# A change to a kernel

A Trainium2 kernel in Tile. Each change is traced through the code before it is run; then its result is given, and at the end why.

## The inputs

From the reference program:

~~~python
D_MODEL = 1024
BATCH = 1
SEQ = 4096
DEPTH = 1
CHUNK = 64
D_MIX = D_MODEL
SB_WIDTH = D_MIX // 2
SB_HEADS = 8
SB_HEAD_DIM = SB_WIDTH // SB_HEADS
SB_QBLOCK = 128
ML_WIDTH = D_MIX - SB_WIDTH
ML_HEADS = 4
ML_HEAD_DIM = ML_WIDTH // ML_HEADS
CONV_K = 4
N_IN = 4 * SB_WIDTH + 5 * ML_WIDTH + 2 * ML_HEADS
EPS = 1e-6
GATE_SCALE = 0.1
kernel_name = "hymba_stickbreaking_mlstm_block"
_drawn_inputs = setup_inputs
def setup_inputs(seed: int = 0) -> dict:
    key = jax.random.key(seed)
    ks = jax.random.split(key, 12)
    x = jax.random.normal(ks[0], (BATCH, SEQ, D_MODEL), jnp.float32)
    norm_g = 1.0 + 0.01 * jax.random.normal(ks[1], (DEPTH, D_MODEL), jnp.float32)
    col_scale = jnp.concatenate([jnp.ones((N_IN - 2 * ML_HEADS,), jnp.float32),
                                 jnp.full((2 * ML_HEADS,), GATE_SCALE, jnp.float32)])
    w_in = jax.random.normal(ks[2], (DEPTH, D_MODEL, N_IN), jnp.float32) * (D_MODEL ** -0.5) * col_scale
    b_igate = 0.1 * jax.random.normal(ks[3], (DEPTH, ML_HEADS), jnp.float32)
    b_fgate = (jnp.linspace(3.0, 6.0, ML_HEADS, dtype=jnp.float32)[None, :]
               + 0.01 * jax.random.normal(ks[4], (DEPTH, ML_HEADS), jnp.float32))
    conv_w = jax.random.normal(ks[5], (DEPTH, CONV_K, 2 * ML_WIDTH), jnp.float32) * (CONV_K ** -0.5)
    conv_b = 0.01 * jax.random.normal(ks[6], (DEPTH, 2 * ML_WIDTH), jnp.float32)
    head_norm_g = 1.0 + 0.01 * jax.random.normal(ks[7], (DEPTH, ML_WIDTH), jnp.float32)
    w_out = jax.random.normal(ks[8], (DEPTH, D_MIX, D_MODEL), jnp.float32) * (D_MIX ** -0.5)
    final_norm_g = 1.0 + 0.01 * jax.random.normal(ks[9], (D_MODEL,), jnp.float32)
    return {"x": x, "norm_g": norm_g, "w_in": w_in, "b_igate": b_igate, "b_fgate": b_fgate,
            "conv_w": conv_w, "conv_b": conv_b, "head_norm_g": head_norm_g,
            "w_out": w_out, "final_norm_g": final_norm_g}
def setup_inputs(seed=0):
    import zlib
    import numpy as np
    out = dict(_drawn_inputs(seed))
    spreads = {}
    factors = {'norm_g': 6.009,
     'b_igate': 200.0,
     'conv_b': 27.427,
     'head_norm_g': 200.0,
     'final_norm_g': 185.208}
    for name, (base, spread) in spreads.items():
        noise = np.random.default_rng([zlib.crc32(name.encode()), seed]).standard_normal(out[name].shape)
        drawn = base * np.exp(spread * noise) if base else spread * noise
        out[name] = __import__('jax').numpy.asarray(drawn.astype(out[name].dtype))
    for name, factor in factors.items():
        out[name] = (out[name] * factor).astype(out[name].dtype)
    return out
~~~

## The kernel

This version passes the check below. Parts that the changes do not touch are left out, as marked.

~~~python
from collections import defaultdict
from contextlib import ExitStack
import concourse.bass as bass
import concourse.tile as tile
from concourse import mybir
from concourse._compat import with_exitstack
from concourse.masks import make_identity
F32 = mybir.dt.float32
F32R = mybir.dt.float32r
F16 = mybir.dt.float16
I32 = mybir.dt.int32
AF = mybir.ActivationFunctionType
ALU = mybir.AluOpType
AX = mybir.AxisListType
PSUM = bass.MemoryType.PSUM
DRAM = bass.MemoryType.DRAM
SEQ = 4096
DM = 1024
NT = SEQ // 128
NB = SEQ // 512
KT = DM // 128
EPS = 1e-6
SU = 256.0
W_TOP = 8192.0
SB_H = 8
SB_D = 64
ML_H = 4
C_SBQ, C_SBK, C_SBV, C_SBZ = 0, 512, 1024, 1536
C_MQ, C_MK, C_MV, C_MO, C_MZ, C_G = 2048, 2560, 3072, 3584, 4096, 4608
T_SLOTS = 12
# ... lines 31 to 35 left out
S_QKV = 2.0 ** -16
S_A = 2.0 ** 15
@with_exitstack
def hymba_kernel(ctx: ExitStack, tc: tile.TileContext, x, norm_g, w_in, b_ig, b_fg, conv_w,
# ... lines 40 to 43 left out
    win_k = win.rearrange("(k p) c -> p k c", p=128)
# ... lines 45 to 58 left out
def dense_pass(ctx, tc, x2, norm_g, win_k, wout_k, fn_g, out2, scr_u, scr_m, dram):
    nc = tc.nc
    V, G, A, PE, SP = nc.vector, nc.gpsimd, nc.scalar, nc.tensor, nc.sync
# ... lines 62 to 65 left out
    pl = ctx.enter_context(tc.tile_pool(name="dp", bufs=1))
    pp = ctx.enter_context(tc.tile_pool(name="dpp", bufs=1, space=PSUM))
    idf = pl.tile([128, 128], F32, name="d_idf")
# ... lines 69 to 74 left out
    SP.dma_start(out=ng, in_=norm_g[0].rearrange("(k p) -> k p", p=128))
    gp = pp.tile([128, KT], F32, name="d_gp")
    PE.transpose(gp, ng, idf[0:KT, 0:KT])
    gk = pl.tile([128, KT], F32, name="d_gk")
    V.tensor_scalar(out=gk, in0=gp, scalar1=1.0 / SU, scalar2=None, op0=ALU.mult)
# ... lines 80 to 84 left out
    pv = pp.tile([128, 4, SB_D], F32, name="d_pv")
# ... lines 86 to 108 left out
    G.iota(kpos, pattern=[[1, 512]], base=0, channel_multiplier=0, allow_small_or_imprecise_dtypes=True)
    qp0 = pl.tile([128, 1], F32, name="d_qp0")
    G.iota(qp0, pattern=[[0, 1]], base=0, channel_multiplier=1, allow_small_or_imprecise_dtypes=True)
# ... lines 112 to 125 left out
    with tc.For_i(0, SB_H // 2, 1) as pair:
        for odd in range(2):
# ... lines 128 to 130 left out
            with tc.For_i(0, NT, 1) as qb:
# ... lines 132 to 135 left out
                for kb in range(NB - 1, -1, -1):
# ... lines 137 to 149 left out
                    for i in range(4):
                        PE.transpose(tps[:, i, :], ss[:, i * 128:(i + 1) * 128], idf)
                    V.tensor_copy(out=aT, in_=tps)
                    for i in range(4):
                        PE.matmul(ops, vv[:, 4 * kb + i, :], aT[:, i, :], start=(kb == NB - 1 and i == 0),
                                  stop=(kb == 0 and i == 3))
                V.tensor_tensor(out=zT, in0=ops, in1=zT, op=ALU.mult)
                SP.dma_start(out=scr_m[bass.ds(qb, 1), odd * 64:odd * 64 + 64, bass.ds(pair, 1), :]
# ... lines 158 to 160 left out
    SP.dma_start(out=wo, in_=wout_k)
    fg = pl.tile([128, DM], F32, name="d_fg")
    SP.dma_start(out=fg, in_=fn_g.partition_broadcast(128))
# ... lines 164 to 168 left out
    with tc.For_i(0, NT, 1) as i:
        SP.dma_start(out=mt, in_=scr_m[bass.ds(i, 1)].rearrange("a p k t -> p (a k) t"))
        SP.dma_start(out=xt, in_=x2[bass.ds(i * 128, 128), :])
        for half in range(2):
            cs = slice(half * 512, (half + 1) * 512)
            for k in range(KT):
                PE.matmul(hps, mt[:, k, :], wo[:, k, cs], start=(k == 0), stop=(k == KT - 1))
            V.tensor_tensor(out=xt[:, cs], in0=hps, in1=xt[:, cs], op=ALU.add)
        A.activation(out=jk, in_=xt, func=AF.Square, accum_out=s1)
        G.tensor_scalar(out=s1, in0=s1, scalar1=1.0 / DM, scalar2=EPS, op0=ALU.mult, op1=ALU.add)
        G.tensor_tensor(out=s1, in0=s1, in1=mh, op=ALU.pow)
        V.scalar_tensor_tensor(out=xt, in0=xt, scalar=s1, in1=fg, op0=ALU.mult, op1=ALU.mult)
        SP.dma_start(out=out2[bass.ds(i * 128, 128), :], in_=xt)
@with_exitstack
def main_pass(ctx, tc, x2, norm_g, win, win_k, b_ig, b_fg, conv_w, conv_b, hn_g, wout_k, fn_g,
              out2, scr_u, scr_m, scr_M, scr_E, flag):
    nc = tc.nc
    V, G, A, PE, SP = nc.vector, nc.gpsimd, nc.scalar, nc.tensor, nc.sync
    const = ctx.enter_context(tc.tile_pool(name="const", bufs=1))
    wp = ctx.enter_context(tc.tile_pool(name="wp", bufs=1))
    up = ctx.enter_context(tc.tile_pool(name="up", bufs=1))
    st = ctx.enter_context(tc.tile_pool(name="st", bufs=5))
    ph = ctx.enter_context(tc.tile_pool(name="ph", bufs=1))
    sm = ctx.enter_context(tc.tile_pool(name="sm", bufs=2))
    pp = ctx.enter_context(tc.tile_pool(name="pp", bufs=1, space=PSUM))
    def ps_tile(tag, shape):
        nb = {"pj": 2, "zu": 3, "at": 1, "o": 2}[tag]
        return pp.tile(shape, F32, tag=tag, name="ps_" + tag, bufs=nb)
    PH = {"kl0": (2560, 1), "kl1": (2560, 1), "v": (2112, 5), "z": (2048, 4), "yx": (2048, 1),
          "bP": (2048, 2), "sA": (2048, 4), "ATh": (2048, 2), "ATl": (2048, 2), "O": (2048, 1),
          "c": (2600, 2), "zml": (2048, 2), "zc": (2048, 1)}
    def ph_tile(tag, shape, dt=F32):
        return ph.tile(shape, dt, tag=tag, name=tag, bufs=PH[tag][1])
    acts = defaultdict(list)
    def at(g, phase=None, fn=None):
        if phase is None:
            g, phase = g
        acts[g, phase].append(fn)
    def run(g, phase):
        for fn in acts.pop((g, phase), []):
# ... lines 209 to 214 stand in the diff
    mhalf = const.tile([128, 4], F32, name="mhalf")
    acc = const.tile([128, 2], F32, name="acc")
    accT = const.tile([2, 1], F32, name="accT")
    GR = const.tile([128, NT, 8], F32, name="GR")
    COLS = const.tile([128, NT, 3, 4], F32, name="COLS")
    R = const.tile([128, 512], F32, name="R")
    mp = const.tile([4, NT + 1], F32, name="mp")
    halo = const.tile([128, 8, 3], F32, name="halo")
    D1 = const.tile([128, 512], F32, name="D1")
    def split(h, l, src, eng_l=None):
        A.activation(out=h, in_=src, func=AF.Copy)
        (eng_l or V).tensor_tensor(out=l, in0=src, in1=h.bitcast(F32), op=ALU.subtract)
    def stage():
        return st.tile([128, DM], F32, tag="st", name="st")
    sc_next = [0]
    class Prep:
        def __init__(self, sid, pieces=None):
            self.sid, self.pieces = sid, pieces
        def top(self):
            m = sm.tile([128, 24], F32, tag="wm", name="wm")
            n = 0
            for r, _, _, _ in self.pieces:
                V.tensor_reduce(out=m[:, n:n + r.shape[1]], in_=r, op=ALU.max, axis=AX.X, apply_absolute_value=True)
                n += r.shape[1]
            mk = m[:, 0:n].rearrange("p (a k) -> p a k", k=KT)
            V.tensor_tensor(out=mk, in0=mk, in1=CT[:, 64:72].unsqueeze(1).to_broadcast([128, n // KT, KT]), op=ALU.mult)
            mx = sm.tile([128, 1], F32, tag="wx", name="wx")
            V.tensor_reduce(out=mx, in_=m[:, 0:n], op=ALU.max, axis=AX.X, apply_absolute_value=True)
            self.mb = sm.tile([128, 128], F32, tag="wmb", name="wmb")
            V.tensor_copy(out=self.mb, in_=mx[:, 0:1].to_broadcast([128, 128]))
        def scale(self):
            ps = ps_tile("zu", [128, 128])
            PE.transpose(ps, self.mb, idf)
            mx = sm.tile([128, 1], F32, tag="wx", name="wx")
            V.tensor_reduce(out=mx, in_=ps, op=ALU.max, axis=AX.X)
            V.tensor_scalar(out=mx, in0=mx, scalar1=1e-30, scalar2=1.0 / W_TOP, op0=ALU.max, op1=ALU.mult)
            V.reciprocal(out=SC[:, self.sid, 0:1], in_=mx)
            V.tensor_scalar(out=SC[:, self.sid, 1:2], in0=mx, scalar1=1.0 / SU, scalar2=None, op0=ALU.mult)
            self.gs = sm.tile([128, KT], F32, tag="wgs", name="wgs")
            V.tensor_scalar(out=self.gs, in0=CT[:, 64:72], scalar1=SC[:, self.sid, 0:1], scalar2=None, op0=ALU.mult)
        def split(self, engines):
            for (r, k0, h, l), e in zip(self.pieces, engines):
                self.mult(r, k0, e)
                A.activation(out=h, in_=r, func=AF.Copy)
                e.tensor_tensor(out=l, in0=r, in1=h, op=ALU.subtract)
        def mult(self, r, k0, e):
            kk, c = r.shape[1], r.shape[2]
            e.tensor_tensor(out=r, in0=r, in1=self.gs[:, k0:k0 + kk].unsqueeze(2).to_broadcast([128, kk, c]), op=ALU.mult)
        def mults(self):
            for r, k0, _, _ in self.pieces:
                self.mult(r, k0, G)
        def highs(self, dsts):
            self.pieces = [(r, k0) + tuple(d()) for (r, k0, _, _), d in zip(self.pieces, dsts)]
            for r, _, h, _ in self.pieces:
                A.activation(out=h, in_=r, func=AF.Copy)
        def lows(self):
            for r, _, h, l in self.pieces:
                G.tensor_tensor(out=l, in0=r, in1=h, op=ALU.subtract)
# ... lines 273 to 275 left out
    def inv(sid):
        return SC[:, sid, 1:2]
    def wt_tile():
        return wp.tile([128, 2, KT, 128], F16, tag="wT", name="wT", bufs=T_SLOTS)
    def wn_tile(tag):
        n = {"wna": 264, "wnb": 256}[tag]
        return wp.tile([128, 2, KT, n], F16, tag=tag, name=tag, bufs=2 if tag == "wna" else 1)
# ... lines 283 to 285 left out
        SP.dma_start(out=r, in_=rawap)
# ... lines 287 to 305 left out
    us = {}
    ub = {}
    def u_of(p):
        B, i = divmod(p, 4)
        if B not in ub:
            ub.pop(B - 2, None)
            ub[B] = up.tile([128, 4, 2, KT, 128], F16, tag="U", name="U", bufs=2)
        return ub[B][:, i]
    def u_load(p):
        SP.dma_start(out=u_of(p), in_=scr_u[p % NT])
    def u_split(p, eng_l=None):
        src = us.pop(p).rearrange("p (k t) -> p k t", k=KT)
        u = u_of(p)
        A.activation(out=u[:, 0], in_=src, func=AF.Copy)
        (eng_l or V).tensor_tensor(out=u[:, 1], in0=src, in1=u[:, 0], op=ALU.subtract)
# ... lines 321 to 323 left out
        SP.dma_start(out=t, in_=x2[p * 128:(p + 1) * 128, :])
    rnorm = {}
    def u_stats(p):
        t = us[p]
        ss = rnorm[p] = sm.tile([128, 1], F32, tag="ss", name="ss")
        ss2 = sm.tile([128, 2], F32, tag="ss2", name="ss2")
        for half in range(2):
            A.activation(out=ph_tile("yx", [128, 512]), in_=t[:, half * 512:(half + 1) * 512], func=AF.Square, scale=DM ** -0.5 / SU,
                         accum_out=ss2[:, half:half + 1])
        G.tensor_scalar(out=ss, in0=ss2[:, 0:1], scalar1=ss2[:, 1:2], scalar2=EPS / SU ** 2, op0=ALU.add, op1=ALU.add)
        G.tensor_tensor(out=ss, in0=ss, in1=mhalf[:, 0:1], op=ALU.pow)
    def u_scale(p):
        t = us[p]
        V.tensor_scalar(out=t, in0=t, scalar1=rnorm.pop(p), scalar2=None, op0=ALU.mult)
# ... lines 338 to 341 left out
        V.tensor_reduce(out=one, in_=idf.rearrange("p (a j) -> p j a", a=4), op=ALU.add, axis=AX.X)
# ... lines 343 to 345 left out
    def x_grid(p):
        t = us[p] = stage()
        src = x2[p * 128:(p + 1) * 128, :].rearrange("(b j) (k a i) -> a j k b i", b=4, a=4, i=32)
# ... lines 349 to 359 left out
        G.tensor_copy(out=sq[:, 0, :], in_=ss4)
        G.tensor_tensor(out=sq[:, 1, :], in0=ss4, in1=sq[:, 0, :].bitcast(F32), op=ALU.subtract)
    def grid_sum(p):
        ps = ps_tile("zu", [128, 2, 4])
# ... lines 364 to 366 left out
        V.tensor_reduce(out=r4, in_=ps.rearrange("p e b -> p b e"), op=ALU.add, axis=AX.X)
        G.tensor_scalar(out=r4, in0=r4, scalar1=EPS / SU ** 2, scalar2=None, op0=ALU.add)
        G.tensor_tensor(out=r4, in0=r4, in1=mhalf, op=ALU.pow)
    gz = {}
    def grid_scale(p):
        r4 = gq4.pop(p)
        t = us[p].rearrange("p (k b i) -> p k b i", k=KT, b=4)
        for h in range(2):
            z = gz[p, h] = ph_tile("zml", [128, KT, 2, 32])
# ... lines 376 to 378 left out
    def grid_T(p):
        t = us[p].rearrange("p (k b i) -> p k b i", k=KT, b=4)
        for h in range(2):
            V.transpose(out=t[:, :, 2 * h:2 * h + 2, :], in_=gz.pop((p, h)))
    def u_T(p, half):
        t, u = us[p], u_of(p)
        ks = slice(4 * half, 4 * half + 4)
        ps = ps_tile("zu", [128, 4, 128])
        for k in range(4):
            c = (4 * half + k) * 128
            PE.transpose(ps[:, k, :], t[:, c:c + 128], idf)
        A.activation(out=u[:, 0, ks, :], in_=ps, func=AF.Copy)
        V.tensor_tensor(out=u[:, 1, ks, :], in0=ps, in1=u[:, 0, ks, :], op=ALU.subtract)
        if half:
            us.pop(p)
    def u_store(p):
        SP.dma_start(out=scr_u[p], in_=u_of(p))
    def t_quantum(g, wt, B, finish):
        run(g, "pre")
        ps = ps_tile("pj", [128, 512])
        p3 = ps.rearrange("p (i t) -> p i t", i=4)
        u = ub[B]
        for k in range(KT):
            for i, (a, b) in enumerate(((0, 0), (0, 1), (1, 0))):
                PE.matmul(p3, wt[:, a, k, :], u[:, :, b, k, :], start=(k == 0 and i == 0), stop=(k == KT - 1 and i == 2))
            if k == 3:
                run(g, "mid")
        finish(ps)
        run(g, "post")
    def n_mm(ps, p, w, c0, n, first, last, passes=None):
        u = u_of(p)
        ops = ((0, 0), (1, 0), (0, 1))
        order = [(i, k) for i in passes for k in range(KT)] if passes else [(i, k) for k in range(KT) for i in range(3)]
        for j, (i, k) in enumerate(order):
            a, b = ops[i]
            PE.matmul(ps[:, c0:c0 + n], u[:, a, k, :], w[:, b, k, 0:n],
                      start=first and j == 0, stop=last and j == len(order) - 1)
    def sb_nat(sw, Q, i):
        ps = ps_tile("pj", [128, 512])
        n_mm(ps, 4 * Q + i, WN[sw], 0, 264 if sw == 0 else 256, True, True)
        fin_v(sw, 4 * Q + i, ps)
    qs = kh = None
    kl = [None, None]
    vt = {}
    zs = {}
    ust = {}
    def sb_alloc():
        nonlocal qs, kh
        qs = wp.tile([128, 4, 512], F16, tag="wnb", name="qs")
        kh = wp.tile([128, 4, 640], F16, tag="kh", name="kh")
        for i in range(2):
            kl[i] = ph_tile(f"kl{i}", [128, 2, 640], F16)
            V.memset(kl[i][64:128, 0, :], 0.0)
            V.memset(kl[i][0:64, 1, :], 0.0)
    def sb_zero(pair):
        V.memset(kh[:, 2 * pair:2 * pair + 2, 0:128], 0.0)
        V.memset(kl[pair][:, :, 0:128], 0.0)
    def sb_scales(s):
        for pair in range(2):
            q, k, z = (inv(WTS[s, f"{n}{pair}"]) for n in "qkz")
            for j, f in enumerate((1.0, -1.0)):
                V.tensor_scalar(out=SX[:, s, pair, j:j + 1], in0=q, scalar1=f * SB_D ** -0.5 / S_QKV ** 2, scalar2=k,
                                op0=ALU.mult, op1=ALU.mult)
            V.tensor_scalar(out=SX[:, s, pair, 2:3], in0=z, scalar1=1.0 / (S_QKV * S_A), scalar2=inv(WNS[s]),
                            op0=ALU.mult, op1=ALU.mult)
    def sb_carry(pair):
        G.tensor_copy(out=kh[:, 2 * pair:2 * pair + 2, 0:128], in_=kh[:, 2 * pair:2 * pair + 2, 512:640])
        G.tensor_copy(out=kl[pair][:, :, 0:128], in_=kl[pair][:, :, 512:640])
    def fin_z(sid, key, tag):
        def f(ps):
            t = ph_tile(tag, [128, 512])
            A.activation(out=t, in_=ps, func=AF.Sigmoid, scale=inv(sid))
            if key[0] == "sb":
                c = ph_tile("zc", [128, 512])
                A.activation(out=c, in_=ps, func=AF.Copy, scale=SX[:, key[1] // NB, key[2], 2:3])
                G.tensor_tensor(out=t, in0=c, in1=t, op=ALU.mult)
            else:
                V.scalar_tensor_tensor(out=t, in0=ps, scalar=inv(sid), in1=t, op0=ALU.mult, op1=ALU.mult)
            zs[key] = t
        return f
    def fin_q(pair):
        def f(ps):
            a, b = 2 * pair, 2 * pair + 1
            lo, hi = slice(0, 64), slice(64, 128)
            A.activation(out=qs[lo, a, :], in_=ps[lo], func=AF.Copy, scale=S_QKV)
            A.activation(out=qs[hi, b, :], in_=ps[hi], func=AF.Copy, scale=S_QKV)
            for d, e, h in ((hi, lo, a), (lo, hi, b)):
                V.scalar_tensor_tensor(out=qs[d, h, :], in0=ps[e], scalar=S_QKV, in1=qs[e, h, :],
                                       op0=ALU.mult, op1=ALU.subtract)
        return f
    def fin_k(pair):
        def f(ps):
            a, b = 2 * pair, 2 * pair + 1
            lo, hi = slice(0, 64), slice(64, 128)
            for d, e, h in ((lo, lo, a), (hi, hi, b), (hi, lo, a), (lo, hi, b)):
                A.activation(out=kh[d, h, 128:640], in_=ps[e], func=AF.Copy, scale=S_QKV)
            for e, odd, h in ((lo, 0, a), (hi, 1, b)):
# ... lines 476 to 490 stand in the diff
        z = ps_tile("zu", [128, 2, 256])
        for j in range(2):
            c = (2 * half + j) * 128
            PE.matmul(z[:, j, :], qs[:, head, c:c + 128], kh[:, head, c:c + 256], start=True, stop=False)
            PE.matmul(z[:, j, :], qs[:, head, c:c + 128], kl[pair][:, odd, c:c + 256], start=False, stop=True)
        b = ph_tile("bP", [128, 2, 256])
        sg = ph_tile("sA", [128, 2, 256])
        A.activation(out=b, in_=z, func=AF.Sigmoid, scale=SX[:, s, pair, 1:2])
        A.activation(out=sg, in_=z, func=AF.Sigmoid, scale=SX[:, s, pair, 0:1])
        for t, fill in ((b, 1.0), (sg, 0.0)):
            G.affine_select(out=t[:, :, 128:256], in_=t[:, :, 128:256], pattern=[[0, 2], [-1, 128]], base=0,
                            channel_multiplier=1, compare_op=ALU.is_gt, fill=fill)
        ust[B, u] = (b, sg)
    def s1b(B, u):
        b, sg = ust[B, u]
        half = u % 2
        bf = b.rearrange("p j t -> p (j t)")[:, ::-1]
        V.tensor_tensor_scan(out=bf, data0=bf, data1=D1[:, ::-1], initial=1.0, op0=ALU.mult, op1=ALU.max)
        G.tensor_tensor(out=sg[:, :, 0:255], in0=sg[:, :, 0:255], in1=b[:, :, 1:256], op=ALU.mult)
        if not (B % NB == 0 and half == 0):
            G.tensor_tensor(out=acc, in0=acc, in1=b[:, :, 0], op=ALU.add)
        ust[B, u] = (b, sg)
    lastd = {}
    def s2(B, u):
        sg = ust[B, u][1]
        prev = lastd.pop("d", None)
        lastd["d"] = sg
        ps = ps_tile("at", [128, 4, 128])
        for i in range(4):
            if i == 0 and prev is None:
                continue
            src = prev[:, 1, 128:256] if i == 0 else sg[:, (i - 1) // 2, ((i - 1) % 2) * 128:((i - 1) % 2) * 128 + 128]
            PE.transpose(ps[:, i, :], src, idf)
        i = 0 if prev is not None else 1
        h = ph_tile("ATh", [128, 4, 128], F16)
        l = ph_tile("ATl", [128, 4, 128], F16)
        A.activation(out=h[:, i:, :], in_=ps[:, i:, :], func=AF.Copy, scale=S_A)
        V.scalar_tensor_tensor(out=l[:, i:, :], in0=ps[:, i:, :], scalar=S_A, in1=h[:, i:, :], op0=ALU.mult, op1=ALU.subtract)
        ust[B, u] = (h, l)
    otile = {}
    def av(s, head, blocks, first=False):
        o = otile[head]
        for (p, q, t, n) in blocks:
            if p < s * NT:
                continue
            q0 = q * 128
            PE.matmul(o[:, q0:q0 + 128 * n], vt[p][:, head, :], t, start=first, stop=False, skip_group_check=True)
            first = False
    def s3(s, B, u):
        head, half = divmod(u, 2)
        hl = ust[B, u]
        if half == 0:
            s3_end(s, B if head else B - 1, (head - 1) % 4, [t[:, 0:1, :] for t in hl])
        else:
# ... lines 545 to 547 left out
            ust.pop((B, u))
    def s3b(s, B, u):
        head, half = divmod(u, 2)
        if half == 0:
            hl = ust.pop((B, u))
            otile[head] = ps_tile("o", [128, 512])
            p0 = 4 * B
            n = 0 if p0 - 1 < s * NT else 1
            av(s, head, [(p0 - 1, 0, t[:, 1:2, :], 1) for t in hl], first=True)
            av(s, head, [(p0, 0, t[:, 2:4, :], 2) for t in hl], first=not n)
# ... lines 558 to 565 left out
        ps = ps_tile("at", [128, 4, 128])
        PE.transpose(ps[:, 0, :], sg[:, 1, 128:256], idf)
        h = ph_tile("ATh", [128, 4, 128], F16)
        l = ph_tile("ATl", [128, 4, 128], F16)
        A.activation(out=h[:, 0, :], in_=ps[:, 0, :], func=AF.Copy, scale=S_A)
        V.scalar_tensor_tensor(out=l[:, 0, :], in0=ps[:, 0, :], scalar=S_A, in1=h[:, 0, :], op0=ALU.mult, op1=ALU.subtract)
# ... lines 572 to 575 left out
    def sb_out(s, B, head):
        pair, odd = divmod(head, 2)
# ... lines 578 to 582 left out
        A.activation(out=t[d], in_=o[e], func=AF.Copy)
        V.tensor_tensor(out=t[d], in0=o[d], in1=t[d], op=ALU.add)
# ... lines 585 to 589 left out
        SP.dma_start(out=scr_m[4 * b:4 * b + 4, :, kt, :].rearrange("i p t -> p i t"),
                     in_=t.rearrange("p (i t) -> p i t", i=4))
    gt = {}
    def gate_T(b, which):
        ps = ps_tile("zu", [4, 512])
# ... lines 595 to 605 left out
        A.activation(out=gt["fa"], in_=gt["fa"], func=AF.Exp, scale=-1.0)
    def gate_ln(b):
        fa = gt["fa"]
        A.activation(out=fa, in_=fa, func=AF.Ln, bias=1.0)
    def gate_rows(b):
        fa, fm, ir = gt["fa"], gt["fm"], gt["i"]
        V.tensor_tensor(out=fm, in0=fm, in1=fa, op=ALU.subtract)
# ... lines 613 to 618 left out
        V.tensor_tensor(out=a, in0=ir, in1=bb, op=ALU.subtract)
# ... lines 620 to 631 left out
        V.tensor_tensor(out=v3(R[0:4]), in0=mp[:, 4 * b:4 * b + 4].unsqueeze(2).to_broadcast([4, 4, 128]), in1=v3(M), op=ALU.subtract)
        V.tensor_tensor(out=v3(R[32:36]), in0=v3(a), in1=v3(M)[:, :, 127:128].to_broadcast([4, 4, 128]), op=ALU.subtract)
        V.scalar_tensor_tensor(out=R[64:68], in0=bb, scalar=-1.0, in1=M, op0=ALU.mult, op1=ALU.subtract)
        SP.dma_start(out=scr_M[:, b * 512:(b + 1) * 512], in_=M)
    def gate_exp(b):
        A.activation(out=R[0:68], in_=R[0:68], func=AF.Exp)
        SP.dma_start(out=scr_E[:, b * 512:(b + 1) * 512], in_=R[0:4])
    def gate_cols(b):
        ps = ps_tile("zu", [128, 4, 128])
        for i in range(4):
            PE.transpose(ps[:, i, :], R[:, i * 128:(i + 1) * 128], idf)
        src = ps.rearrange("p c (q h) -> p c q h", q=4)
        V.tensor_copy(out=COLS[:, 4 * b:4 * b + 4, :, :], in_=src[:, :, 1:4, 0:4])
# ... lines 645 to 666 left out
        A.activation(out=t[:, 0:260].rearrange("p (h e) -> p h e", h=2)[:, :, 0:128],
                     in_=ps[:, 0:256].rearrange("p (h e) -> p h e", h=2), func=AF.Copy, scale=inv(WNS[sw]))
        A.activation(out=t[:, 260:516], in_=ps[:, 256:512], func=AF.Sigmoid, scale=inv(WBS[sw]))
# ... lines 670 to 675 left out
            mD[hh] = ph_tile("bP", [128, 4, 128])
            mE[hh] = ph_tile("sA", [128, 4, 128])
# ... lines 678 to 684 left out
        V.tensor_tensor(out=D, in0=D, in1=col(b, 2, h).to_broadcast([128, 4, 128]), op=ALU.subtract)
        G.affine_select(out=D, in_=D, pattern=[[0, 4], [1, 128]], base=0, channel_multiplier=-1,
                        compare_op=ALU.is_ge, fill=1e30)
    def ml_exp(hh):
        A.activation(out=mD[hh], in_=mD[hh], func=AF.Exp, scale=-1.0)
# ... lines 690 to 692 left out
        sc = ps_tile("zu", [128, 4, 128])
        kt = ps_tile("at", [128, 4, 128])
# ... lines 695 to 698 left out
        V.tensor_tensor(out=mD[hh], in0=sc, in1=mD[hh], op=ALU.mult)
        kw = ph_tile("ATh", [128, 4, 128])
        V.tensor_tensor(out=kw, in0=kt, in1=col(b, 0, h).to_broadcast([128, 4, 128]), op=ALU.mult)
# ... lines 702 to 704 left out
        V.tensor_copy(out=dec[hh], in_=mE[hh][:, :, 127])
        V.tensor_tensor(out=e, in0=e, in1=ys[hh, 0], op=ALU.mult)
# ... lines 707 to 714 left out
        for half, tag in ((0, "o"), (1, "zu")):
# ... lines 716 to 723 left out
    def m3(s, b, hh, p0):
        h = 2 * s + hh
        H = ph_tile("ATl", [128, 4, 128])
# ... lines 727 to 731 left out
        for half in range(2):
            ps = ps_tile("zu", [128, 2, 130])
            for j in range(2):
                c = 2 * half + j
                PE.matmul(ps[:, j, :], mD[hh][:, c, :], vaug(p0 + c, hh), start=True, stop=False)
                PE.matmul(ps[:, j, :], qe[:, c, :], mC[hh][:, c, :], start=False, stop=True)
            tiles.append(ps)
            A.activation(out=dn[:, 2 * half:2 * half + 2], in_=ps[:, :, 128], func=AF.Abs)
        V.tensor_tensor(out=dn, in0=dn, in1=COLS[:, 4 * b:4 * b + 4, 1, h], op=ALU.max)
        V.reciprocal(out=dn, in_=dn)
# ... lines 742 to 747 left out
        rs = sm.tile([128, 4], F32, tag="rs", name="rs")
        G.tensor_scalar(out=rs, in0=mv[:, :, 1], scalar1=EPS, scalar2=None, op0=ALU.add)
        G.tensor_tensor(out=rs, in0=rs, in1=mhalf, op=ALU.pow)
        mH[hh] = (H, mv, rs)
    def m3b(hh):
        H, mv, rs = mH[hh]
        for c in range(4):
            V.tensor_scalar(out=H[:, c, :], in0=H[:, c, :], scalar1=mv[:, c, 0:1], scalar2=rs[:, c:c + 1],
                            op0=ALU.subtract, op1=ALU.mult)
    def m4(s, b, hh):
        h = 2 * s + hh
        H = mH[hh][0]
        ps = ps_tile("at", [128, 4, 128])
        for c in range(4):
            PE.transpose(ps[:, c, :], H[:, c, :], idf)
        z = zs.pop(("ml", hh))
        V.scalar_tensor_tensor(out=z, in0=ps.rearrange("p c l -> p (c l)"), scalar=CT[:, 96 + h:97 + h], in1=z,
# ... lines 765 to 767 left out
    WTS, WNS, WBS = {}, {}, {}
    def sb_cols(s):
        return {"z0": C_SBZ + 256 * s, "z1": C_SBZ + 256 * s + 128, "q0": C_SBQ + 256 * s, "q1": C_SBQ + 256 * s + 128,
                "k0": C_SBK + 256 * s, "k1": C_SBK + 256 * s + 128}
    def ml_cols(s):
        return {"z0": C_MZ + 256 * s, "z1": C_MZ + 256 * s + 128, "q0": C_MQ + 256 * s, "q1": C_MQ + 256 * s + 128,
                "k0": C_MK + 256 * s, "k1": C_MK + 256 * s + 128}
    ORD = ["z0", "z1", "q0", "k0", "q1", "k1"]
    ORD2 = ["q0", "k0", "q1", "k1", "z0", "z1"]
    def sb_g(B):
        return SB_SLOTS * B
    def ml_g(B):
        return SB_TOTAL + ML_SLOTS * B
    c_g = SB_TOTAL + ML_TOTAL
    def blk_g(Q):
        return sb_g(Q) if Q < 2 * NB else ml_g(Q - 2 * NB)
    for B in range(2 * NB):
        s = B // NB
        for u in range(8):
            g = sb_g(B) + 5 + u
            at(g, "pre", lambda s=s, B=B, u=u: s1(s, B, u))
            at(g, "mid", lambda B=B, u=u: s1b(B, u))
            at(g + 2, "pre", lambda B=B, u=u: s2(B, u))
            at(g + 3, "pre", lambda s=s, B=B, u=u: s3(s, B, u))
            at(g + 3, "mid", lambda s=s, B=B, u=u: s3b(s, B, u))
        nxt = (B + 1) % NB != 0
        for pair in range(2):
            g = sb_g(B) + 8 + 4 * pair
            if nxt:
                at(g, "mid", lambda pair=pair: sb_carry(pair))
            elif B + 1 < 2 * NB:
                at(g, "mid", lambda pair=pair: sb_zero(pair))
    at(sb_g(0) + 4, "pre", lambda: sb_scales(0))
    at(sb_g(NB) - 1, "post", lambda: sb_scales(1))
    g = sb_g(2 * NB) + 5
    at(g + 1, "mid", lambda: s_flush(2 * NB - 1))
    at(g + 3, "pre", lambda: s_flush2(2 * NB - 1))
    for p in range(4, 128 + 4):
        Q, i = divmod(p, 4)
        gq = blk_g(Q - 1)
        if p < NT:
            if Q == 1:
                at(gq + i, "pre", lambda p=p: x_in(p))
                at(gq + 1 + i, "pre", lambda p=p: (u_stats(p), u_scale(p)))
                gu = gq + i + 3
                at(gu, "pre", lambda p=p: u_T(p, 0))
                at(gu, "mid", lambda p=p: u_T(p, 1))
                at(gu, "post", lambda p=p: u_store(p))
            else:
                at(gq + i - 2, "pre", lambda p=p: x_grid(p))
                at(gq + i, "pre", lambda p=p: grid_stats(p))
                at(gq + i + 1, "mid", lambda p=p: grid_sum(p))
                at(gq + i + 2, "pre", lambda p=p: grid_scale(p))
                gu = gq + i + 2
                at(gu, "mid", lambda p=p: grid_T(p))
                at(gu + 1, "mid", lambda p=p: u_split(p, V if p % 2 else G))
        elif p < 128:
            at(gq + 1 + i, "pre", lambda p=p: u_load(p))
    for b in range(NB):
        g = sb_g(NB + b)
        at(g, "pre", lambda b=b: gate_T(b, 0))
        at(g + 1, "pre", lambda b=b: gate_T(b, 1))
        at(g + 2, "mid", lambda b=b: gate_e(b))
        at(g + 4, "pre", lambda b=b: gate_ln(b))
        at(g + 4, "mid", lambda: G.memset(R, 0.0))
        at(g + 5, "pre", lambda b=b: gate_rows(b))
        at(g + 6, "pre", lambda b=b: gate_max(b))
        at(g + 7, "mid", lambda b=b: gate_args(b))
        at(g + 10, "mid", lambda b=b: gate_exp(b))
        at(g + 11, "pre", lambda b=b: gate_cols(b))
    for B in range(2 * NB):
        s, b = divmod(B, NB)
        g = ml_g(B)
        p0 = 4 * (2 * NB + B)
        at(g + 5, "post", lambda s=s, b=b: ml_load(s, b))
        for hh in range(2):
            at(g + 6 + hh, "post", lambda s=s, b=b, hh=hh: ml_prep(s, b, hh))
            at(g + 7 + hh, "mid", lambda hh=hh: ml_exp(hh))
            at(g + 7 + hh, "mid", lambda hh=hh: m_qe(hh))
            at(g + 8 + hh, "post", lambda s=s, b=b, hh=hh: m1(s, b, hh))
            at(g + 10 + hh, "pre", lambda s=s, b=b, hh=hh, p0=p0: m2(s, b, hh, p0))
            at(g + 11 + hh, "mid", lambda s=s, b=b, hh=hh, p0=p0: m3(s, b, hh, p0))
            at(g + 12 + hh, "mid", lambda hh=hh: m3b(hh))
            at(g + 14 + hh, "pre", lambda s=s, b=b, hh=hh: m4(s, b, hh))
    def dst_T(key):
        def f():
            WT[key] = wt_tile()
# ... lines 855 to 862 left out
    for name in ORD:
        WTS[0, name] = new_sid()
    WNS[0] = new_sid()
# ... lines 866 to 874 left out
                when = steps(gi, (0, "pre"), (1, "pre"), (2, "mid"), (2, "post"), (6, "pre"), (6, "post"))
# ... lines 876 to 893 left out
    def wo_load(i):
        box = []
        def ld():
            r = stage()
            half, k0 = (1, 2 * i) if i < 4 else (0, 2 * i - 8)
# ... lines 899 to 939 left out
    mb = {}
    def m_split(i):
        if i // 2 not in mb:
            mb.pop(i // 2 - 2, None)
            mb[i // 2] = up.tile([128, 2, 2, KT, 128], F32R, tag="U", name="U", bufs=2)
        u = mb[i // 2][:, i % 2]
        for j in range(2):
            ks = slice(4 * j, 4 * j + 4)
            split(u[:, 0, ks, :], u[:, 1, ks, :], mt.pop((i, j)))
    def c_mm(ps, i, half, c0, n, mid=None):
        u = mb[i // 2][:, i % 2]
        for k in range(KT):
            wh, wl = WO["ab"[half], k // 2]
            cs = slice((k % 2) * 512 + c0, (k % 2) * 512 + c0 + n)
            for j, (a, w) in enumerate(((0, wh), (1, wh), (0, wl))):
                PE.matmul(ps, u[:, a, k, :], w[:, cs], start=(k == 0 and j == 0), stop=(k == KT - 1 and j == 2))
            if k == 3 and mid:
                mid()
    def c_add(ps, hsl, sq):
        V.tensor_tensor(out=hsl, in0=ps, in1=hsl, op=ALU.add)
        A.activation(out=ph_tile("kl0", list(hsl.shape)), in_=hsl, func=AF.Square, scale=DM ** -0.5, accum_out=sq)
    def c_quantum(g, i, half):
        run(g, "pre")
        ps = ps_tile("pj", [128, 512])
        c_mm(ps, i, half, 0, 512, lambda: run(g, "mid"))
        if i not in hs2:
            hs2[i] = sm.tile([128, 2], F32, tag="hs2", name="hs2", bufs=3)
        c_add(ps, xt[i][:, half * 512:(half + 1) * 512], hs2[i][:, half:half + 1])
        run(g, "post")
    def c_last(g):
        run(g, "pre")
        i = NT - 1
        t, sq = xt.pop(i), hs2.pop(i)
        last = sm.tile([128, 1], F32, tag="ss", name="ss")
        y = ph_tile("kl1", [128, 512])
        for c0, dst in ((0, sq[:, 0:1]), (256, last)):
            ps = ps_tile("pj", [128, 256])
# ... lines 977 to 986 left out
        A.activation(out=t[:, 512:1024], in_=t[:, 512:1024], func=AF.Copy, scale=last)
        SP.dma_start(out=out2[i * 128:(i + 1) * 128, 512:1024], in_=t[:, 512:1024])
        run(g, "mid")
        run(g, "post")
    def c_norm(i):
        t = xt[i]
        ss = sm.tile([128, 1], F32, tag="ss", name="ss")
        ss2 = hs2.pop(i)
        G.tensor_scalar(out=ss, in0=ss2[:, 0:1], scalar1=ss2[:, 1:2], scalar2=EPS, op0=ALU.add, op1=ALU.add)
        G.tensor_tensor(out=ss, in0=ss, in1=mhalf[:, 0:1], op=ALU.pow)
        xt[i] = (t, ss)
    def c_out(i):
        t, ss = xt.pop(i)
        for half in range(2):
            hsl = t[:, half * 512:(half + 1) * 512]
            V.scalar_tensor_tensor(out=hsl, in0=hsl, scalar=ss, in1=fng[half], op0=ALU.mult, op1=ALU.mult)
        SP.dma_start(out=out2[i * 128:(i + 1) * 128, :], in_=t)
    with tc.manual_schedule():
        x_in(0)
        crow = ph_tile("O", [128, 3, 128])
        A.dma_start(out=crow[0:8, 0, :], in_=norm_g[0].rearrange("(g p) -> g p", p=128))
        G.memset(mhalf, -0.5)
        A.activation(out=mp[:, 0:1], in_=mhalf[0:4, 0:1], func=AF.Square)
        make_identity(nc, idf)
# ... lines 1011 to 1027 stand in the diff
        V.memset(mp[:, 0:1], 0.0)
        V.memset(R, 0.0)
        def consts(j, n, c):
            ps = ps_tile("zu", [128, 128])
            PE.transpose(ps[:, 0:n], crow[0:n, j, :], idf[0:n, 0:n])
# ... lines 1033 to 1102 stand in the diff
            grid_consts()
            kc = CT[:, 0:40].rearrange("p (t g) -> p t g", t=5)[:, :, 4:8]
            V.tensor_scalar(out=kc, in0=kc, scalar1=128.0 ** -0.5, scalar2=None, op0=ALU.mult)
        at(6, "mid", const_rest)
        for Q in range(4 * NB):
            g = blk_g(Q)
            sw = Q // NB
            b = Q % NB
            if sw < 2:
                sid = {name: WTS[sw, name] for name in ORD}
                fin = {"z0": fin_z(sid["z0"], ("sb", Q, 0), "z"), "z1": fin_z(sid["z1"], ("sb", Q, 1), "z"),
                       "q0": fin_q(0), "q1": fin_q(1), "k0": fin_k(0), "k1": fin_k(1)}
                order = ORD if Q else ORD2
            else:
                s = sw - 2
                sid = {name: WTS[sw, name] for name in ORD}
                fin = {"z0": fin_z(sid["z0"], ("ml", 0), "zml"), "z1": fin_z(sid["z1"], ("ml", 1), "zml"),
                       "q0": fin_conv(sid["q0"], s, b, 0, 0), "k0": fin_conv(sid["k0"], s, b, 0, 1),
                       "q1": fin_conv(sid["q1"], s, b, 1, 0), "k1": fin_conv(sid["k1"], s, b, 1, 1)}
                order = ORD if Q == 2 * NB else ORD2
            for i, name in enumerate(order):
                t_quantum(g + (i if Q else 2 + i), WT[sw, name], Q, fin[name])
            if Q == 0:
                continue
            if sw < 2:
                for i in range(4):
                    gi = g + 6 + i // 2
                    run(gi, "pre" if i % 2 == 0 else "mid")
                    sb_nat(sw, Q, i)
                    if i % 2:
                        run(gi, "post")
            else:
                for i in range(4):
                    gi = g + 6 + i
                    run(gi, "pre")
                    ps = ps_tile("pj", [128, 512])
                    n_mm(ps, 4 * Q + i, WN[sw], 0, 256, True, True)
                    run(gi, "mid")
                    n_mm(ps, 4 * Q + i, WB[sw], 256, 256, True, True)
                    fin_vo(sw, 4 * Q + i, ps)
                    run(gi, "post")
        seq = [(0, 1), (1, 1), (0, 0), (1, 0)]
        for i in range(2, NT):
# ... lines 1146 to 1148 left out
        for i in range(NT):
            n = max(where[i, 0], where[i, 1])
            n_first = min(where[i, 0], where[i, 1])
            at(c_g + max(n_first - 2, 0), "pre", lambda i=i: x_load(i))
            if i < NT - 1:
                at(c_g + n + 1, "pre", lambda i=i: c_norm(i))
                at(c_g + n + 2, "pre", lambda i=i: c_out(i))
            if i >= 4:
                at(c_g + 2 * i - 6, "pre", lambda i=i: m_load(i))
                at(c_g + 2 * i - 4, "mid", lambda i=i: m_split(i))
        def flag_max(src, dst, n):
            pt = ps_tile("zu", [n, src.shape[0]])
            PE.transpose(pt, src, idf[0:src.shape[0], 0:src.shape[0]])
            V.tensor_reduce(out=dst, in_=pt, op=ALU.max, axis=AX.X)
        at(c_g + 8, "mid", lambda: flag_max(acc, accT, 2))
        at(c_g + 9, "mid", lambda: flag_max(accT, flag, 1))
        for n, (i, half) in enumerate(seq[:-1]):
            c_quantum(c_g + n, i, half)
# ... lines 1167 to 1173 left out
def kernel(**inputs):
# ... lines 1175 to 1181 left out
    for name in _INS:
        a = _np.ascontiguousarray(inputs[name])
        arrays[f"in_{name}_dram"] = a
        args.append(nc.dram_tensor(f"in_{name}_dram", a.shape, _mybir.dt.from_np(a.dtype), kind="ExternalInput").ap())
    for i, (shape, dtype) in enumerate(_OUTS):
        dt = _mybir.dt.from_np(_np.dtype(dtype))
        args.append(nc.dram_tensor(f"out_{i}_dram", shape, dt, kind="ExternalOutput").ap())
# ... lines 1189 to 1193 left out
~~~

## The check

Each version is built for the chip and then run in the instruction-level simulator with its race detector on. The run must end, and the outputs must be finite and agree with the reference within bounds. A version can fail by a data race, a semaphore race, a deadlock, NaN or inf, wrong values, a read of memory that it has not written, or a refusal by the build. The simulator fills memory that was never written with NaN and refuses most reads of bytes that still belong to an earlier tile. Tile gives a tile its slot at its first write; tiles of one tag take their slots in the order in which the code first writes them, while other ready work may be reordered; a deadlock over slots is found when the kernel is built. The race detector takes semaphore waits and drains, with what follows from them, as order. Queue order serves between TensorE's matmuls and transposes, except in the row-tile case below; on another engine it does not order a compute instruction's write after an earlier compute instruction's read, whatever the distance. It also counts as data races, when nothing orders them, two engines on one PSUM bank and 32-partition quadrant, reads included; two matmuls from different row tiles of one tiling mode into one bank and quadrant; and two Pool instructions in which different Q7 cores both read or both write the same 16 partitions, the cores being counted from each operand's start partition. A wait on an engine's compute instruction covers its earlier compute instructions. Most reads of SBUF or PSUM bytes last written under another tensor's name are refused, padding included.

## Change 1, to the kernel above

~~~diff
--- before.py
+++ after.py
@@ -209,6 +209,7 @@
             fn()
     SC = const.tile([128, 40, 2], F32, name="SC")
     SX = const.tile([128, 2, 2, 3], F32, name="SX")
+    SV = const.tile([128, 1], F32, name="SV")
     idf = const.tile([128, 128], F32, name="idf")
     CT = const.tile([128, 128], F32, name="CT")
     gb = const.tile([4, 2], F32, name="gb")
@@ -476,15 +477,15 @@
                 V.scalar_tensor_tensor(out=kl[pair][e, odd, 128:640], in0=ps[e], scalar=S_QKV,
                                        in1=kh[e, h, 128:640], op0=ALU.mult, op1=ALU.subtract)
         return f
-    def fin_v(s, p, ps):
+    def fin_v(s, p, ps, scale=S_QKV, gate_scale=None):
         t = ph_tile("v", [128, 4, 128], F16)
         src = ps[:, 0:256].rearrange("p (h d) -> p h d", h=4)
-        A.activation(out=t[:, :, 0:64], in_=src, func=AF.Copy, scale=S_QKV)
-        V.scalar_tensor_tensor(out=t[:, :, 64:128], in0=src, scalar=S_QKV, in1=t[:, :, 0:64],
+        A.activation(out=t[:, :, 0:64], in_=src, func=AF.Copy, scale=scale)
+        V.scalar_tensor_tensor(out=t[:, :, 64:128], in0=src, scalar=scale, in1=t[:, :, 0:64],
                                op0=ALU.mult, op1=ALU.subtract)
         vt[p] = t
         if s == 0:
-            V.tensor_scalar(out=GR[:, p % NT, :], in0=ps[:, 256:264], scalar1=inv(WNS[s]), scalar2=None, op0=ALU.mult)
+            V.tensor_scalar(out=GR[:, p % NT, :], in0=ps[:, 256:264], scalar1=gate_scale or inv(WNS[s]), scalar2=None, op0=ALU.mult)
     def s1(s, B, u):
         head, half = divmod(u, 2)
         pair, odd = divmod(head, 2)
@@ -1011,17 +1012,12 @@
         pn = WN[0] = wn_tile("wna")
         for name in ORD:
             WT[0, name] = wt_tile()
-        first = []
+        vraw = wp.tile([128, KT, 264], F32, tag="wna", name="vraw", bufs=2)
+        for j in range(2):
+            SP.dma_start(out=vraw[:, 4 * j:4 * j + 4, 0:256], in_=win_k[:, 4 * j:4 * j + 4, C_SBV:C_SBV + 256])
+        SP.dma_start(out=vraw[:, :, 256:264], in_=win_k[:, :, C_G:C_G + 8])
         x_in(1)
-        for i in range(2):
-            for j in range(2):
-                r = ph_tile(("bP", "sA")[i], [128, 4, 128])
-                SP.dma_start(out=r, in_=win_k[:, 4 * j:4 * j + 4, C_SBV + 128 * i:C_SBV + 128 * i + 128])
-                first.append((r, 4 * j) + tuple(pn[:, a, 4 * j:4 * j + 4, 128 * i:128 * i + 128] for a in range(2)))
-        rg = sm.tile([128, KT, 8], F32, tag="wg", name="wg", bufs=1)
-        SP.dma_start(out=rg, in_=win_k[:, :, C_G:C_G + 8])
-        first.append((rg, 0, pn[:, 0, :, 256:264], pn[:, 1, :, 256:264]))
-        pv = Prep(WNS[0], first)
+        pv = Prep(WNS[0], [])
         V.memset(acc, 0.0)
         G.memset(D1, 0.0)
         G.memset(D1[:, 255:256], 1.0)
@@ -1033,70 +1029,116 @@
             V.tensor_copy(out=CT[:, c:c + n], in_=ps[:, 0:n])
         def wfill(name, tag):
             return w_first(WTS[0, name], WT[0, name], sb_cols(0)[name], tag)
-        def u_first(p, between=None):
-            u_T(p, 0)
-            if between:
-                between()
-            u_T(p, 1)
+        u32 = {}
+        def u_first(p):
+            t, u = us.pop(p), u_of(p)
+            u32[p] = wt_tile().rearrange("p a k t -> p (a k t)").bitcast(F32).rearrange("p (k t) -> p k t", k=KT)
+            for half in range(2):
+                ks = slice(4 * half, 4 * half + 4)
+                ps = ps_tile("zu", [128, 4, 128])
+                for k in range(4):
+                    c = (4 * half + k) * 128
+                    PE.transpose(ps[:, k, :], t[:, c:c + 128], idf)
+                if half:
+                    A.activation(out=u32[p][:, ks, :], in_=ps, func=AF.Copy)
+                else:
+                    V.tensor_copy(out=u32[p][:, ks, :], in_=ps)
+        def u_parts(p, eng):
+            u = u_of(p)
+            A.activation(out=u[:, 0], in_=u32[p], func=AF.Copy)
+            eng.tensor_tensor(out=u[:, 1], in0=u32[p], in1=u[:, 0], op=ALU.subtract)
             u_store(p)
+        vps = {}
+        def v_mm(p):
+            ps = vps[p] = ps_tile("pj", [128, 512])
+            for k in range(KT):
+                PE.matmul(ps[:, 0:264], u32[p][:, k, :], vraw[:, k, :], start=(k == 0), stop=(k == KT - 1))
+        def v_fin(p):
+            fin_v(0, p, vps.pop(p), SV[:, 0:1], 1.0 / SU)
+        def v_top():
+            m = sm.tile([128, 24], F32, tag="wm", name="wm")
+            V.tensor_reduce(out=m[:, 0:KT], in_=vraw, op=ALU.max, axis=AX.X, apply_absolute_value=True)
+            mx = sm.tile([128, 1], F32, tag="wx", name="wx")
+            V.tensor_reduce(out=mx, in_=m[:, 0:KT], op=ALU.max, axis=AX.X)
+            pv.mb = sm.tile([128, 128], F32, tag="wmb", name="wmb")
+            V.tensor_copy(out=pv.mb, in_=mx[:, 0:1].to_broadcast([128, 128]))
+        def v_scale():
+            pv.scale()
+            V.tensor_scalar(out=SV, in0=SC[:, WNS[0], 0:1], scalar1=S_QKV, scalar2=None, op0=ALU.mult)
+        def gk(k0):
+            return CT[:, 64 + k0:68 + k0].unsqueeze(2).to_broadcast([128, 4, 264])
         warm = ps_tile("o", [128, 512])
         for i in range(WARM):
             PE.matmul(warm[:, 0:128], idf, idf, start=True, stop=True)
         u_stats(0)
         u_scale(0)
         consts(0, KT, 64)
+        u_first(0)
         u_stats(1)
         x_in(2)
+        qk = [wfill("q0", "ATh")]
         x_in(3)
-        later = [wfill("q0", "ATh"), wfill("k0", "ATl")]
+        qk += [wfill("k0", "ATl"), wfill("q1", "bP"), wfill("k1", "sA")]
+        V.tensor_tensor(out=vraw[:, 0:4], in0=vraw[:, 0:4], in1=gk(0), op=ALU.mult)
+        G.tensor_tensor(out=vraw[:, 4:8], in0=vraw[:, 4:8], in1=gk(4), op=ALU.mult)
+        u_scale(1)
+        v_mm(0)
+        u_first(1)
+        v_top()
+        u_stats(2)
+        v_mm(1)
+        v_scale()
+        v_fin(0)
+        u_scale(2)
+        u_first(2)
+        u_stats(3)
+        v_fin(1)
+        qk[0].top()
+        run(0, "pre")
+        v_mm(2)
+        run(0, "mid")
+        run(0, "post")
+        run(1, "pre")
+        qk[0].scale()
+        u_scale(3)
+        u_first(3)
+        qk[0].split([G, V])
+        u_parts(0, V)
+        u_parts(1, V)
+        v_fin(2)
+        qk[1].top()
+        v_mm(3)
+        qk[1].scale()
+        qk[1].split([G, V])
+        u_parts(2, V)
+        v_fin(3)
+        u_parts(3, V)
+        run(1, "mid")
+        run(1, "post")
+        sb_alloc()
+        sb_zero(0)
+        sb_zero(1)
         SP.dma_start(out=crow[0:32, 1, :], in_=conv_w[0].rearrange("t (g p) -> (t g) p", p=128))
         SP.dma_start(out=crow[32:40, 1, :], in_=conv_b[0].rearrange("(g p) -> g p", p=128))
         SP.dma_start(out=crow[0:4, 2, :], in_=hn_g[0].rearrange("(g p) -> g p", p=128))
         SP.dma_start(out=gb[:, 0:1], in_=b_ig.rearrange("o h -> h o"))
         SP.dma_start(out=gb[:, 1:2], in_=b_fg.rearrange("o h -> h o"))
-        sb_alloc()
-        u_first(0, lambda: u_scale(1))
-        pv.top()
-        pv.scale()
-        pv.split([G, V, G, V, V])
-        u_stats(2)
-        u_first(1)
-        for p in range(3):
-            ps = ps_tile("pj", [128, 512])
-            n_mm(ps, p, pn, 0, 264, True, False, (0,))
-            if p < 2:
-                u_scale(p + 2)
-            if p == 0:
-                u_stats(3)
-            else:
-                later[p - 1].scale()
-                later[p - 1].split([G, V])
-            n_mm(ps, p, pn, 0, 264, False, True, (1, 2))
-            if p < 2:
-                u_first(p + 2)
-            fin_v(0, p, ps)
-            if p < 2:
-                later[p].top()
-        run(0, "pre")
-        later = [wfill("q1", "bP"), wfill("k1", "sA")]
-        run(0, "mid")
-        run(0, "post")
-        run(1, "pre")
-        for w in later:
-            w.top()
-        sb_nat(0, 0, 3)
-        run(1, "mid")
-        run(1, "post")
-        for w in later:
-            w.scale()
-            w.split([V, V])
-        sb_zero(0)
-        sb_zero(1)
+        qk[2].top()
+        at(2, "mid", qk[2].scale)
+        at(2, "mid", lambda: qk[2].split([G, V]))
+        at(2, "post", qk[3].top)
+        at(3, "mid", qk[3].scale)
+        at(3, "mid", lambda: qk[3].split([G, V]))
         for i, name in enumerate(("z0", "z1")):
-            w = wfill(name, ("ATh", "ATl")[i])
-            at(2 + i, "pre", w.top)
-            at(2 + i, "mid", w.scale)
-            at(2 + i, "post", lambda w=w: w.split([G, G]))
+            box = []
+            at(2, "pre", lambda i=i, name=name, box=box: box.append(wfill(name, ("ATh", "ATl")[i])))
+            at(3 + i, "post" if i == 0 else "pre", lambda box=box: box[0].top())
+            at(4 + i, "mid", lambda box=box: box[0].scale())
+            at(4 + i, "mid", lambda box=box: box[0].split([G, V]))
+        vs = vraw.rearrange("p k c -> p (k c)")
+        at(8, "mid", lambda: G.tensor_scalar(out=vs, in0=vs, scalar1=SC[:, WNS[0], 0:1], scalar2=None, op0=ALU.mult))
+        at(10, "pre", lambda: A.activation(out=pn[:, 0], in_=vraw, func=AF.Copy))
+        at(10, "post", lambda: G.tensor_tensor(out=pn[:, 1], in0=vraw, in1=pn[:, 0], op=ALU.subtract))
         def const_rest():
             consts(1, 40, 0)
             consts(2, 4, 96)
~~~

### Trace

1. Hunks in order.
 - A const tile `SV` [128,1] F32 is added.
 - `fin_v` gains `scale` and `gate_scale`.
 - The raw V weights move from ph tags bP/sA/wg to `vraw` [128,8,264] F32 in tag "wna". `pv` becomes a `Prep` with no pieces.
 - `u_first` now copies transposes into `u32` tiles from tag "wT". New: `u_parts`, `v_mm` (fp32 matmul into "pj"), `v_fin`, `v_top`, `v_scale`, `gk`.
 - The opening sequence is rewritten. q1/k1 preparation goes to steps 2 and 3, z0/z1 to steps 2 to 5, and the fp16 pair `pn` is filled at steps 8 and 10.

2. Slots of "wna". `wn_tile("wna")` is 2·8·264·2 = 8448 bytes; `vraw` is 8·264·4 = 8448 bytes. The size matches and bufs is 2 in both. `vraw` is written first, by DMA, and `pn` at step 10, so each has its own slot. The three DMAs cover columns 0:256 and 256:264 for all eight k, so every `vraw` byte is written under its own name before `V.tensor_tensor(out=vraw[:, 0:4]...)`. Closed.

3. Slots of "wT". One tile is 2·8·128·2 = 4096 bytes; as F32 that is 1024 elements, viewed [8,128]. Four `u32` tiles plus six `WT[0,*]` make 10, within `T_SLOTS = 12`. The last readers of `u32` are `u_parts(3, V)` and `v_mm(3)`, both emitted before step 2, so later sets can reuse those slots. Each half of `u32[p]` is written, by V and by A, before `v_mm(p)`. Closed.

4. "pj" has two buffers. `v_mm(0)` and `v_mm(1)` fill both; `v_fin(0)` and `v_fin(1)` come before `v_mm(2)`; `v_fin(2)` comes before `v_mm(3)`. At most two are live. Output is 264 fp32 = 1056 bytes, inside one 2 KiB bank. The Trainium skill's PSUM page limits a matmul output to one bank, which holds here. No slot cycle arises.

5. Numerics of V. Is the scale still right? `vraw` is multiplied by `CT[:,64:72]`, the norm gain, in both halves. `u32` carries the factor SU. `fin_v` with `SV = SC0·S_QKV` gives the same as weights multiplied by SC0 and then S_QKV; the gate uses `1.0 / SU`, matching an unscaled weight. `v_scale` precedes `v_fin(0)`, so `SV` is written before its first read. At step 8 G multiplies `vraw` by SC0; at 10 "pre" and "post" the high and low parts go to `pn`. The first use of `pn` is `sb_nat(0, 1, ..)`, six steps after step `SB_SLOTS`. Q = 0's last printed quantum is z1 at 2+5 = 7, so Q = 1 follows that and the fill precedes its natural-order quanta. Closed.

6. `us` and the stages. `u_first(p)` pops `us[p]`; `u_stats` and `u_scale` for each p come earlier: 0 scale then first; 1 scale then first; 2 and 3 likewise. `u_parts` writes both halves of the `U` slices and then stores. Q = 0's quanta start at step 2, after `u_parts(3, V)`. Closed.

7. ph tags. The body of `w_first` is left out; its tags are given by `wfill`: q0 ATh, k0 ATl, q1 bP, k1 sA. z0 and z1 reuse ATh and ATl from step 2 "pre", after `qk[0].split` and `qk[1].split`. `s1` first takes bP/sA at 5 "pre"; q1 is split at 2 "mid" and k1 at 3 "mid". `s2` takes ATh/ATl at 7 "pre"; z0 splits at 4 "mid" and z1 at 5 "mid". No old tile is held past its successor.

8. Weight readiness for Q = 0. `t_quantum(g + 2 + i)` with ORD2 runs q0 at 2, k0 at 3, q1 at 4, k1 at 5, z0 at 6, z1 at 7. Splits: q0 and k0 before step 2, q1 at 2 "mid", k1 at 3 "mid", z0 at 4 "mid", z1 at 5 "mid". Every matmul reads written weights.

9. Who reads the scales in `SC`? `Prep.scale` writes them: `V.tensor_scalar(out=SC[:, self.sid, 1:2], ...)`. A reader that the diff does not move is `at(sb_g(0) + 4, "pre", lambda: sb_scales(0))`, where `sb_g(0)` = 0, so step 4 "pre". Its body takes `q, k, z = (inv(WTS[s, f"{n}{pair}"]) for n in "qkz")`, and `inv` is `SC[:, sid, 1:2]`.
 - Pair 0: q0 and k0 are scaled before step 2, but z0's scale is `at(4 + i, "mid", ...box[0].scale())` with i = 0, that is 4 "mid".
 - Pair 1: q1 at 2 "mid", k1 at 3 "mid", z1 at 5 "mid".
 Before the change the z scales stood at `at(2 + i, "mid", w.scale)`, that is 2 and 3 "mid", ahead of the reader.

10. Does any line close this? `t_quantum` calls `run(g, "pre")` first and `run(g, "mid")` after k == 3, so at step 4 `sb_scales(0)` is emitted before z0's scale, and z1's follows a whole step later. Emission order defines the dataflow, so Tile treats the later scale as a write after this read, not as its producer. `SC` is one const tile with no initial fill in any printed line; each sid's two columns come only from `scale`. Thus `V.tensor_scalar(out=SX[:, s, pair, 2:3], in0=z, ...)` reads bytes of `SC` never written, for both pairs. `SX[..., 2:3]` then feeds `fin_z`'s `A.activation(out=c, in_=ps, func=AF.Copy, scale=SX[..., 2:3])` at steps 6 and 7, and the gate `zs`, for all blocks of sweep 0.

11. Remaining places. The "wx", "wmb" and "wgs" rings have two buffers each, and each top is followed by its scale before a third use: qk[2] scale at 2 "mid", qk[3] top at 2 "post" and scale at 3 "mid", z0 top at 3 "post" and scale at 4 "mid". `G.tensor_tensor` on `vraw[:, 4:8]` is SBUF only and legal for GpSimd.

12. Weighing. Slots, banks, weights and the V numerics close. The one fault is the early `sb_scales(0)`, fixed by program order and met on every schedule. The forecast is a read of never-written `SC` columns; were it let through, the NaN fill would spread through the stick-breaking gate.

Verdict before the run: it reads memory that it has not written, or goes out of bounds (chance of passing: 4 in 100).

### Result

The version read memory that it had not written, or went out of bounds.

~~~text
RuntimeError: Attempt to read data for sbuf tensor SC_86 (id: 7) accessed memory that's uninitialized
~~~

## Trying a fix

Steps 9 and 10 found this: `SC_86` is the const tile `SC`, and the refused read is `in0=z` in `sb_scales(0)`. Moving that call past step 5 "mid" would make `s1` at 5 "pre" too early, so the z factors need their own later call.

~~~diff
--- before.py
+++ after.py
@@ -437,9 +437,11 @@
     def sb_scales(s):
         for pair in range(2):
-            q, k, z = (inv(WTS[s, f"{n}{pair}"]) for n in "qkz")
+            q, k = (inv(WTS[s, f"{n}{pair}"]) for n in "qk")
             for j, f in enumerate((1.0, -1.0)):
                 V.tensor_scalar(out=SX[:, s, pair, j:j + 1], in0=q, scalar1=f * SB_D ** -0.5 / S_QKV ** 2, scalar2=k,
                                 op0=ALU.mult, op1=ALU.mult)
-            V.tensor_scalar(out=SX[:, s, pair, 2:3], in0=z, scalar1=1.0 / (S_QKV * S_A), scalar2=inv(WNS[s]),
+    def sb_zscales(s):
+        for pair in range(2):
+            V.tensor_scalar(out=SX[:, s, pair, 2:3], in0=inv(WTS[s, f"z{pair}"]), scalar1=1.0 / (S_QKV * S_A), scalar2=inv(WNS[s]),
                             op0=ALU.mult, op1=ALU.mult)
     def sb_carry(pair):
@@ -800,5 +802,6 @@
                 at(g, "mid", lambda pair=pair: sb_zero(pair))
     at(sb_g(0) + 4, "pre", lambda: sb_scales(0))
-    at(sb_g(NB) - 1, "post", lambda: sb_scales(1))
+    at(sb_g(0) + 5, "post", lambda: sb_zscales(0))
+    at(sb_g(NB) - 1, "post", lambda: (sb_scales(1), sb_zscales(1)))
     g = sb_g(2 * NB) + 5
     at(g + 1, "mid", lambda: s_flush(2 * NB - 1))
~~~

The q and k scales are written by 3 "mid", before 4 "pre"; their factors reach `s1` at 5 "pre". Both z scales are written by 5 "mid", their factors at 5 "post", and `fin_z` first reads them in step 6. Sweep 1 keeps its time and arithmetic. No tile or slot is added. The remaining risk is a second fault in the rewritten opening, whose helper `w_first` is left out, or in the later fill of `pn`. Chance of passing: 82 in 100.

The patched version passed the check.

The run confirms that the delayed z factors cure the fault: each z scale is written before its reader, and `fin_z` follows. No check is loosened and the new opening stays whole, with only the z factors computed later than the change had them. The sweep 1 lines keep their place, and no run tested them apart. The patched version was not run on a chip.

## Why change 1 failed

The rule: Tile takes dependencies from the order of the code, so a write emitted after a read waits for that read and does not feed it. It comes from Tile's way of tracking reads and writes, and the check's text adds that a read of memory not yet written fails. Before the change, `at(2 + i, "mid", w.scale)` wrote both z scales ahead of the reader. A chip would be harmed: by the code, leftover SBUF bytes would scale the gates z0 and z1 of the whole first sweep.

The trace in hindsight. The forecast was right. Steps 9 and 10 decided it and hold. Recounted, the z quanta do fall at steps 6 and 7 (2 + 4, 2 + 5), and the wna and wT sizes, 8448 and 4096 bytes, hold. Step 1 slips on three details that do not bear on the verdict: `rg`, with tag `wg`, was a tile of the `sm` pool and not of `ph`; the loads of q1 and k1 and `qk[2].top()` are emitted before step 2; and step 8 only scales `vraw`, while `pn` is written at step 10 alone. Step 5 rested on the unprinted `SB_SLOTS`, and step 7 on the left-out body of `w_first`. The result settles the doubt in step 10 whether an unseen line fills `SC`: none does for the bytes that were read. The patched version keeps the code of the closings of steps 2 to 8 and passed the check.

To carry over. When a change delays the step at which a value is computed, find every scheduled reader of that value, unchanged lines included, and compare step and phase: in Tile a writer emitted later does not feed an earlier read.
